# A change to a kernel

A Trainium2 kernel in Tile for eight cores. Each change is traced through the code before it is run; then its result is given, and at the end why.

## The inputs

From the reference program:

~~~python
D_MODEL = 1024
BATCH = 1
SEQ = 2048
DEPTH = 1
GRID_W = 64
CTX_LEN = 256
N_MOD = 6
H_ATTN = 8
KV_ATTN = 2
HD_ATTN = 64
GQA_GROUP = H_ATTN // KV_ATTN
ATTN_WIDTH = H_ATTN * HD_ATTN
KV_WIDTH = KV_ATTN * HD_ATTN
ROPE_THETA = 10000.0
ROPE_PAIRS_AXIS = HD_ATTN // 4
Q_BLOCK = 128
H_GDN = 4
DK_GDN = 128
DV_GDN = 128
GDN_QK = H_GDN * DK_GDN
GDN_QKV_WIDTH = H_GDN * (2 * DK_GDN + DV_GDN)
GDN_WIDTH = H_GDN * DV_GDN
GDN_CHUNK = 64
SHORT_CONV = 3
MIX_WIDTH = ATTN_WIDTH + GDN_WIDTH
IN_SPLITS = (ATTN_WIDTH, KV_WIDTH, KV_WIDTH, GDN_QKV_WIDTH, GDN_WIDTH, H_GDN, H_GDN, H_GDN, H_GDN)
IN_WIDTH = ATTN_WIDTH + 2 * KV_WIDTH + GDN_QKV_WIDTH + GDN_WIDTH + 4 * H_GDN
D_FF = 2816
FFN_CONV = 3
EPS = 1e-6
kernel_name = "hymba_style_attn_gdn_dit_block"
_drawn_inputs = setup_float32
def setup_float32(seed: int = 0) -> dict:
    key = jax.random.key(0)
    ks = jax.random.split(key, 24)
    f32 = jnp.float32
    L = DEPTH
    def normal(k, shape, scale):
        return scale * jax.random.normal(k, shape, f32)
    def gain(k, shape):
        return 1.0 + 0.05 * jax.random.normal(k, shape, f32)
    a_log = jnp.log(jax.random.uniform(ks[12], (2, L, H_GDN), f32, 1.0, 16.0))
    dt = jnp.exp(jax.random.uniform(ks[13], (2, L, H_GDN), f32, float(np.log(1e-3)), float(np.log(1e-1))))
    dt_bias = dt + jnp.log(-jnp.expm1(-dt))
    return {
        "x": normal(ks[0], (BATCH, SEQ, D_MODEL), 1.0),
        "c": normal(ks[1], (BATCH, D_MODEL), 1.0),
        "ctx": normal(ks[2], (BATCH, CTX_LEN, D_MODEL), 1.0),
        "c_ctx": normal(ks[3], (D_MODEL,), 1.0),
        "w_mod": normal(ks[4], (L, D_MODEL, N_MOD * D_MODEL), 0.5 * D_MODEL ** -0.5),
        "b_mod": normal(ks[5], (L, N_MOD * D_MODEL), 0.02),
        "norm1_g": gain(ks[6], (L, D_MODEL)),
        "w_in": normal(ks[7], (L, D_MODEL, IN_WIDTH), D_MODEL ** -0.5),
        "q_norm_g": gain(ks[8], (L, HD_ATTN)),
        "k_norm_g": gain(ks[9], (L, HD_ATTN)),
        "attn_out_g": gain(ks[10], (L, ATTN_WIDTH)),
        "conv_qkv_w": normal(ks[11], (L, SHORT_CONV, GDN_QKV_WIDTH), SHORT_CONV ** -0.5),
        "a_log_f": a_log[0],
        "a_log_b": a_log[1],
        "dt_bias_f": dt_bias[0],
        "dt_bias_b": dt_bias[1],
        "gdn_norm_g": gain(ks[14], (L, DV_GDN)),
        "w_out": normal(ks[15], (L, MIX_WIDTH, D_MODEL), MIX_WIDTH ** -0.5),
        "norm2_g": gain(ks[16], (L, D_MODEL)),
        "w_up": normal(ks[17], (L, D_MODEL, 2 * D_FF), D_MODEL ** -0.5),
        "ffn_conv_w": normal(ks[18], (L, FFN_CONV, 2 * D_FF), FFN_CONV ** -0.5),
        "ffn_conv_b": normal(ks[19], (L, 2 * D_FF), 0.02),
        "w_down": normal(ks[20], (L, D_FF, D_MODEL), D_FF ** -0.5),
        "final_norm_g": gain(ks[21], (D_MODEL,)),
    }
def setup_float32(seed=0):
    import zlib
    import numpy as np
    out = dict(_drawn_inputs(seed))
    spreads = {}
    factors = {'ctx': 5.204,
     'norm1_g': 4.635,
     'q_norm_g': 8.0,
     'k_norm_g': 8.0,
     'attn_out_g': 25.66,
     'a_log_f': 3.335,
     'gdn_norm_g': 7.881,
     'norm2_g': 3.79,
     'ffn_conv_b': 8.0}
    for name, (base, spread) in spreads.items():
        noise = np.random.default_rng([zlib.crc32(name.encode()), seed]).standard_normal(out[name].shape)
        drawn = base * np.exp(spread * noise) if base else spread * noise
        out[name] = jnp.asarray(drawn.astype(out[name].dtype))
    for name, factor in factors.items():
        out[name] = (out[name] * factor).astype(out[name].dtype)
    return out
def setup_inputs():
    return {k: jnp.asarray(v).astype(jnp.bfloat16) for k, v in setup_float32(0).items()}
~~~

## The kernel

This version passes the check below. Parts that the changes do not touch are left out, as marked.

~~~python
import numpy as np
from concourse import mybir
import concourse.bass as bass
BF = mybir.dt.bfloat16
F16 = mybir.dt.float16
F32 = mybir.dt.float32
A = mybir.ActivationFunctionType
OP = mybir.AluOpType
X = mybir.AxisListType.X
GROUPS = [list(range(8))]
AXES = ("core_a", "core_b", "hbm")
EPS = 1e-6
NH = 258
NC_ = 292
def input_shard_spec():
    return {"w_mod": (None, None, AXES), "b_mod": (None, AXES)}
def _tables():
    t = np.arange(2048)
    row = (t // 64).astype(np.float32)
    col = (t % 64).astype(np.float32)
    inv = (10000.0 ** (-np.arange(16, dtype=np.float32) / 16)).astype(np.float32)
    ang = np.concatenate([row[:, None] * inv, col[:, None] * inv], -1).astype(np.float32)
    rope = np.concatenate([np.cos(ang), np.sin(ang)], -1).astype(np.float32)
    tri = np.zeros((8, 128, 11, 128), np.float32)
    hm = np.ones((8, 128, 4), np.float32)
# ... lines 26 to 45 left out
    return rope, tri.reshape(8, 128, 1408), hm, np.eye(128, dtype=np.float32)
def kernel(tc, ins, outs):
    nc = tc.nc
    V, S, T, G = nc.vector, nc.scalar, nc.tensor, nc.gpsimd
# ... lines 50 to 55 left out
    pid = nc.sync.partition_id()
    def exchange(parts, sync, kind="rearrange", pattern="R p S f -> S p R f"):
        with tc.collective(replica_groups=GROUPS, shared_outs=sync, sems=1) as cc:
            (recv,) = cc.sems
            inc = 0
            for dst, src in parts:
                inc += cc.remote_dma_broadcast_einops(dst, src, remote_sem=recv, **{kind: pattern})
            cc.wait_inc(recv, inc, acquire=sync)
    persist = tc.sbuf_pool(name="persist", bufs=1)
    P = persist.__enter__()
# ... lines 66 to 68 left out
    AP_ = a_cm.__enter__()
    ps_cm = tc.psum_pool(name="psp", bufs=2)
    PS = ps_cm.__enter__()
    W = AP_.tile([128, 8, 2832], BF, name="W")
    h = AP_.tile([128, 8, NC_], F16, name="h")
    NS = 416
    rg = AP_.tile([128, 8, NS], F32, name="rg")
    sg32 = AP_.tile([128, 8, NS], F32, name="sg32")
    sa = AP_.tile([64, 8, 544], F16, name="sa")
    sav = AP_.tile([128, 8, 196], BF, name="sav")
    e_cm = tc.sbuf_pool(name="epool", bufs=1, side="right")
    AE = e_cm.__enter__()
    wm = AE.tile([128, 8, 768], BF, name="wm")
    xt = AE.tile([128, 3, 1024], BF, name="xt")
    prow = AE.tile([84, 128], BF, name="prow")
    warm = P.tile([128, 1], F32, name="warm")
# ... lines 85 to 88 left out
    eye = P.tile([128, 128], F32, name="eye")
# ... lines 90 to 102 left out
    NPR = r
# ... lines 104 to 119 left out
    rp = C1.tile([128, 2, 64], F32, name="rp")
    nc.sync.dma_start(out=rp[:], in_=d_rope[bass.ds(pid * 256, 256), :].rearrange("(t p) c -> p t c", p=128))
    hm = P.tile([128, 4], F32, name="hm")
    nc.sync.dma_start(out=hm[:], in_=d_hm[bass.ds(pid, 1), :, :].rearrange("o p c -> p (o c)"))
    gqk_b = C1.tile([128, 2, 64], BF, name="gqk_b")
    nc.sync.dma_start(out=gqk_b[:, 0, :], in_=ins["q_norm_g"].broadcast_to([128, 64]))
    nc.sync.dma_start(out=gqk_b[:, 1, :], in_=ins["k_norm_g"].broadcast_to([128, 64]))
    abp_b = C1.tile([128, 16], BF, name="abp_b")
# ... lines 128 to 131 left out
    tri = C1.tile([128, 11, 128], F32, name="tri")
    nc.sync.dma_start(out=tri[:], in_=d_tri[bass.ds(pid, 1), :, :].rearrange("o p (a b) -> p (o a) b", a=11))
    fgb = P.tile([128, 1024], BF, name="fgb")
    nc.sync.dma_start(out=fgb[:], in_=ins["final_norm_g"][:].unsqueeze(0).broadcast_to([128, 1024]))
    eyeb = P.tile([128, 128], BF, name="eyeb")
    eyeh = P.tile([128, 128], F16, name="eyeh")
    V.tensor_copy(eyeb[:], eye[:])
    V.tensor_copy(eyeh[:], eye[:])
    mh = P.tile([128, 32], F32, name="mh")
    V.memset(mh[:], -0.5)
    epst = P.tile([128, 1], F32, name="epst")
    V.memset(epst[:], EPS)
    onesb = P.tile([128, 128], BF, name="onesb")
    V.memset(onesb[:], 1.0 / 1024)
    ones32 = P.tile([128, 128], F32, name="ones32")
    V.memset(ones32[:], 1.0)
    one1 = P.tile([128, 1], BF, name="one1")
    V.memset(one1[:], 1.0)
    pT_ps = PS.tile([128, 84], BF, name="pT_ps", tag="hs", bufs=1)
    T.transpose(pT_ps[:, 0:NPR], prow[0:NPR, :], eyeb[0:NPR, 0:NPR])
    pT = P.tile([128, 84], F32, name="pT")
    V.tensor_copy(pT[:, 0:NPR], pT_ps[:, 0:NPR])
    sc_ = AE.tile([128, 8, 2], F16, name="sc_")
    S.activation(sc_[:].rearrange("p k w -> p w k"), pT[:, 0:16].rearrange("p (w k) -> p w k", w=2), A.Silu)
    m_ps = PS.tile([128, 6, 2], F32, name="m_ps", tag="hs", bufs=1)
# ... lines 157 to 159 left out
    mine = P.tile([128, 6, 2], F32, name="mine")
    ob = offs["b_mod"]
    V.tensor_tensor(out=mine[:], in0=m_ps[:], in1=pT[:, ob:ob + 6].unsqueeze(2).broadcast_to([128, 6, 2]), op=OP.add)
    every = P.tile([128, 48, 2], F32, name="every")
    exchange([(every[:].rearrange("p (r b) w -> p r (b w)", r=8), mine[:].rearrange("p b w -> p (b w)"))], [every[:]],
             kind="repeat", pattern="R p f -> S p R f")
    ss = AE.tile([128, 3], F32, name="ss")
    sqj = AE.tile([128, 1024], BF, name="sqj")
    V.memset(ss[:], 1.0)
    nrow = [128, 128, 36]
    xh = AE.tile([128, 3, 1024], F16, name="xh")
    rs = AE.tile([128, 3], F32, name="rs")
# ... lines 172 to 174 left out
        V.tensor_scalar(out=rs[0:n, i:i + 1], in0=ss[0:n, i:i + 1], scalar1=1.0 / 1024, scalar2=EPS, op0=OP.mult, op1=OP.add)
        G.tensor_tensor(out=rs[0:n, i:i + 1], in0=rs[0:n, i:i + 1], in1=mh[0:n, 0:1], op=OP.pow)
        V.tensor_scalar(out=xh[0:n, i, :], in0=xt[0:n, i, :], scalar1=rs[0:n, i:i + 1], scalar2=None, op0=OP.mult)
    tps = []
    for k2 in range(4):
        tp = PS.tile([128, 2, NC_], F16, name="tp", tag="g", bufs=5)
# ... lines 181 to 188 left out
    xT = P.tile([128, 8, NH], BF, name="xT")
    with tc.high_priority(offset=-250):
        for k in range(8):
            tb = PS.tile([128, 260], BF, name="tb", tag="hm", bufs=1)
# ... lines 193 to 201 left out
    a1 = P.tile([128, 8, 2], F32, name="a1")
    n1 = offs["norm1_g"]
    V.tensor_scalar(out=a1[:], in0=every[:, 8:16, :], scalar1=1.0, scalar2=None, op0=OP.add)
    V.tensor_tensor(out=a1[:], in0=a1[:], in1=pT[:, n1:n1 + 8].unsqueeze(2).broadcast_to([128, 8, 2]), op=OP.mult)
# ... lines 206 to 215 left out
    AP_ = q_cm.__enter__()
    hc4 = AP_.tile([128, 8, 4, 32], F16, name="hc4")
    V.tensor_copy(hc4[:], h[:, :, 259:291].unsqueeze(2).broadcast_to([128, 8, 4, 32]))
    V.tensor_scalar(out=h[:, :, 0:259:258], in0=h[:, :, 0:259:258], scalar1=hm[:, 0:1], scalar2=None, op0=OP.mult)
    V.tensor_scalar(out=h[:, :, 257:292:34], in0=h[:, :, 257:292:34], scalar1=hm[:, 1:2], scalar2=None, op0=OP.mult)
    gqk = C1.tile([128, 2, 64], F32, name="gqk")
    G.tensor_scalar(out=gqk[:, 0, :], in0=gqk_b[:, 0, :], scalar1=0.125, scalar2=0.0, op0=OP.mult, op1=OP.add)
    G.tensor_copy(gqk[:, 1, :], gqk_b[:, 1, :])
    rt = C1.tile([128, 2, 2, 4, 32], F32, name="rt")
# ... lines 225 to 230 left out
    ge = AP_.tile([128, 3, 3, 8], F32, name="ge")
    araw = AP_.tile([128, 3, 8], F32, name="araw")
    V.tensor_copy(ge[:, :, 2, :], abp_b[:, 0:8].unsqueeze(1).broadcast_to([128, 3, 8]))
    def project(t):
# ... lines 235 to 238 left out
        if lat:
            q_ps = PS.tile([128, 8, 64], F32, name="q_ps", tag="g", bufs=5)
            for k in range(8):
                T.matmul(q_ps[:].rearrange("p a b -> p (a b)"), lh(k), W[:, k, 0:512], start=(k == 0), stop=(k == 7))
        kv_ps = PS.tile([128, 272], F32, name="kv_ps", tag="g" if lat else "att_o", bufs=5 if lat else 1)
# ... lines 244 to 250 left out
    def finish(t, q_ps, kv_ps):
        lat = t < 2
        nt = 128 if lat else 32
        nq = 10 if lat else 2
        h0 = 10 - nq
        qk = AP_.tile([128, 10, 64], F32, name="qk", bufs=2)
        sq = AP_.tile([128, 10, 64], F32, name="sq", bufs=2)
# ... lines 258 to 261 left out
        if lat:
            S.activation(qk[:, 0:8, :], q_ps[:], A.Copy)
        S.activation(qk[:, 8:10, :], kps, A.Copy)
        st = AP_.tile([128, 10], F32, name="st", bufs=2)
        V.tensor_reduce(out=st[:, h0:10], in_=sq[:, h0:10], op=OP.add, axis=X)
        S.activation(st[:, h0:10], st[:, h0:10], A.Sqrt, bias=epst[:, 0:1], scale=1.0 / 64)
        V.reciprocal(st[:, h0:10], st[:, h0:10])
        qr = AP_.tile([128, 10, 64], F16, name="qr", bufs=2)
        stb = st[:, h0:10].unsqueeze(2).broadcast_to([128, nq, 64])
        if lat:
            m4 = AP_.tile([128, 4, 10, 32], F32, name="m4", bufs=2)
            rr = AP_.tile([128, 10, 64], F32, name="rr", bufs=2)
            for j, half in enumerate((0, 1, 1, 0)):
                eng = V if j < 3 else G
                for w, (ha, hb) in enumerate(((0, 8), (8, 10))):
                    eng.tensor_tensor(out=m4[:, j, ha:hb, :], in0=qk[:, ha:hb, 32 * half:32 * half + 32],
                                      in1=rt[:, t, w, j, :].unsqueeze(1).broadcast_to([128, hb - ha, 32]), op=OP.mult)
            V.tensor_tensor(out=rr[:, :, 0:32], in0=m4[:, 0], in1=m4[:, 1], op=OP.subtract)
            V.tensor_tensor(out=rr[:, :, 32:64], in0=m4[:, 2], in1=m4[:, 3], op=OP.add)
            V.tensor_tensor(out=qr[:], in0=rr[:], in1=stb, op=OP.mult)
        else:
            V.tensor_tensor(out=qk[:, 8:10, :], in0=qk[:, 8:10, :], in1=gqk[:, 1, :].unsqueeze(1).broadcast_to([128, 2, 64]), op=OP.mult)
            V.tensor_tensor(out=qr[:, 8:10, :], in0=qk[:, 8:10, :], in1=stb, op=OP.mult)
        if lat:
            tq = PS.tile([64, 8, 128], F16, name="tq", tag="g", bufs=5)
# ... lines 287 to 289 left out
        tk = PS.tile([64, 2, 128], F16, name="tk", tag="hm", bufs=1)
# ... lines 291 to 293 left out
        for g in range(2):
            S.activation(sa[:, 4 * g:4 * g + 4, ko:ko + nt], tk[:, g, 0:nt].unsqueeze(1).broadcast_to([64, 4, nt]), A.Copy)
    def gates_in(t, kv_ps):
        for g in range(2):
            vsrc = kv_ps[:, 128 + 64 * g:192 + 64 * g].unsqueeze(1).broadcast_to([128, 4, 64])
            vdst = savs[t][:, 4 * g:4 * g + 4, 0:64]
            if t < 2:
                S.activation(vdst, vsrc, A.Copy)
            else:
                S.activation(vdst, vsrc, A.Copy, scale=hm[:, 2:3])
        V.tensor_tensor(out=araw[:, t, :], in0=kv_ps[:, 256:264], in1=abp_b[:, 8:16], op=OP.add)
        V.tensor_scalar(out=ge[:, t, 1, :], in0=kv_ps[:, 264:272], scalar1=-1.0, scalar2=85.0, op0=OP.mult, op1=OP.min)
# ... lines 306 to 310 left out
    V.tensor_scalar(out=ge[:, :, 0, :], in0=araw[:], scalar1=-1.0, scalar2=None, op0=OP.mult)
    V.tensor_tensor(out=ge[:, :, 0, :], in0=araw[:], in1=ge[:, :, 0, :], op=OP.min)
    S.activation(ge[:], ge[:], A.Exp)
    S.activation(warm[:], ge[:, 0, 0, 0:1], A.Silu)
    ra = C1.tile([128, 8, 544], F16, name="ra")
    V.memset(ra[64:128], 0.0)
    V.memset(ra[64:65, :, 256:512], 64.0)
    rv = C1.tile([128, 8, 196], BF, name="rv")
# ... lines 319 to 321 left out
    nrm_ps = PS.tile([128, 3, 4, 2], F32, name="nrm_ps", tag="att_o", bufs=1)
    for c3 in (1, 0, 2):
        for hh in range(4):
            blk = 4 * c3 + hh
            u_ps = PS.tile([128, NC_], F32, name="u_ps", tag="g", bufs=5)
            for k in range(8):
                T.matmul(u_ps[:], W[:, k, 768 + 128 * blk:896 + 128 * blk], h[:, k, :], start=(k == 0), stop=(k == 7))
            tcv = AP_.tile([128, 290], F32, name="tcv", bufs=3)
            S.activation(tcv[:], u_ps[:, 1:291], A.Copy, scale=pT[:, cw + 12 + blk:cw + 13 + blk])
            V.scalar_tensor_tensor(out=tcv[:], in0=u_ps[:, 0:290], scalar=pT[:, cw + blk:cw + blk + 1], in1=tcv[:], op0=OP.mult, op1=OP.add)
            V.scalar_tensor_tensor(out=tcv[:], in0=u_ps[:, 2:292], scalar=pT[:, cw + 24 + blk:cw + 25 + blk], in1=tcv[:], op0=OP.mult, op1=OP.add)
            dl_ = sg[:, hh, 0:768].rearrange("p (t e) -> p t e", t=2)[:, :, 128 * c3:128 * c3 + 128]
            S.activation(dl_, tcv[:, 0:256].rearrange("p (t e) -> p t e", t=2), A.Silu)
            if c3:
                S.activation(sg[:, hh, 768 + 32 * (c3 - 1):800 + 32 * (c3 - 1)], tcv[:, 258:290], A.Silu)
            else:
                pass
        for t in range(2):
# ... lines 340 to 344 left out
        if c3 < 2:
            s4 = AP_.tile([128, 4, 3, 128], BF, name="s4")
# ... lines 347 to 349 left out
            if c3:
                v4 = sg[:, 0:4, 768:800].unsqueeze(2).broadcast_to([128, 4, 4, 32])
                V.tensor_tensor(out=s4[:, :, 2, :].rearrange("p h (a b) -> p h a b", a=4), in0=v4, in1=v4, op=OP.mult)
            for hh in range(4):
                for t in range(3 if c3 else 2):
                    T.matmul(nrm_ps[:, t, hh, 1 - c3:2 - c3], s4[:, hh, t, :], one1[:], start=True, stop=True)
                if c3 == 0:
                    T.matmul(nrm_ps[:, 2, hh, 1:2], s4[:, hh, 0, :], one1[:], start=True, stop=True)
    exchange([(rg[:], sg32[:])], [rg[:]])
    lnn = AP_.tile([128, 3, 16], F32, name="lnn")
    V.tensor_copy(lnn[:, 0, 0:4], sg[:, 0:4, 256:257].rearrange("p a b -> p (a b)"))
    V.tensor_scalar(out=lnn[:, :, 0:8], in0=ge[:, :, 0, :], scalar1=1.0, scalar2=None, op0=OP.add)
    V.tensor_scalar(out=lnn[:, :, 8:16], in0=nrm_ps[:].rearrange("p t h q -> p t (h q)"), scalar1=EPS, scalar2=None, op0=OP.add)
    S.activation(lnn[:], lnn[:], A.Ln)
    S.activation(warm[:], lnn[:, 0, 0:1], A.Exp)
    V.tensor_scalar(out=araw[:], in0=araw[:], scalar1=0.0, scalar2=None, op0=OP.max)
    gp = AP_.tile([128, 3, 8, 4], F32, name="gp")
    V.tensor_scalar(out=ge[:, :, 1, :], in0=ge[:, :, 1, :], scalar1=1.0, scalar2=None, op0=OP.add)
    V.reciprocal(gp[:, :, :, 1], ge[:, :, 1, :])
    V.tensor_tensor(out=araw[:], in0=araw[:], in1=lnn[:, :, 0:8], op=OP.add)
    V.scalar_tensor_tensor(out=gp[:, :, :, 0], in0=araw[:], scalar=-1.0, in1=ge[:, :, 2, :], op0=OP.mult, op1=OP.mult)
    for d in range(2):
        V.tensor_scalar(out=gp[:, :, 4 * d:4 * d + 4, 2:4], in0=lnn[:, :, 8:16].rearrange("p t (h q) -> p t h q", q=2), scalar1=-0.5, scalar2=None, op0=OP.mult)
    gx = C1.tile([128, 8, 12], F32, name="gx")
    gr = C1.tile([128, 8, 12], F32, name="gr")
    for t in range(2):
        V.tensor_copy(gx[:, 0:4, 4 * t:4 * t + 4], gp[:, t, 0:4])
        V.tensor_copy(gx[:, 4:8, 4 - 4 * t:8 - 4 * t], gp[:, t, 4:8])
    V.tensor_scalar(out=gx[:, :, 8:12], in0=gp[:, 2], scalar1=hm[:, 2:3], scalar2=None, op0=OP.mult)
    exchange([(gr[:], gx[:])], [gr[:]])
    dirv = pid // 4
    wk32 = C1.tile([128, 18, 192], F32, name="wk32")
    wk = wk32[:].bitcast(BF)
    rgf = rg[:].rearrange("p r e -> p (r e)")
    with nc.allow_non_contiguous_dma("chunk reorder"):
        for m in range(2):
            for kv in range(2):
# ... lines 387 to 391 left out
    kc = C1.tile([128, 256], F16, name="kc")
# ... lines 393 to 395 left out
    vc = C1.tile([128, 2, 65], BF, name="vc")
    V.memset(vc[:], 1.0)
    with nc.allow_low_precision("three of the four summands are exact zeros"):
        V.tensor_reduce(out=vc[:, :, 0:64], in_=rv[:, :, 130:194].rearrange("p (m i) e -> p m e i", m=2), op=OP.add, axis=X)
    def kblk(kb):
        if kb < 16:
            return ra[:, kb // 2, 256 + 128 * (kb % 2):384 + 128 * (kb % 2)]
        return kc[:, 128 * (kb - 16):128 * (kb - 15)]
    def vblk(kb):
        if kb < 16:
            return rv[:, kb // 2, 65 * (kb % 2):65 * (kb % 2) + 65]
        return vc[:, kb - 16, :]
    oat = C1.tile([128, 18, 64], BF, name="oat")
    V.memset(oat[:, 0:18:17, :], 0.0)
    marks = {}
    def max_units(qg):
        mc = C1.tile([128, 4], F16, name="mc", bufs=2)
        for qi in range(4):
            qt = 4 * qg + qi
            mp = C1.tile([128, 5], F32, name="mp", bufs=2)
            qap = ra[:, qt // 2, 128 * (qt % 2):128 * (qt % 2) + 128]
            for s in range(5):
                wd = 512 if s < 4 else 256
                m_ps2 = PS.tile([128, 512], F32, name="m_ps2", tag="hm", bufs=1)
                T.matmul(m_ps2[:, 0:wd], qap, ra[:, 2 * s:2 * s + 2, 256:512] if s < 4 else kc[:], start=True, stop=True)
                V.tensor_reduce(out=mp[:, s:s + 1], in_=m_ps2[:, 0:wd], op=OP.max, axis=X)
                if s == 4:
                    mx = C1.tile([128, 1], F32, name="mx", bufs=2)
                    V.tensor_reduce(out=mx[:], in_=mp[:], op=OP.max, axis=X)
                    V.tensor_scalar(out=mc[:, qi:qi + 1], in0=mx[:], scalar1=-1.0 / 64, scalar2=None, op0=OP.mult)
                yield "m"
        r_ps = PS.tile([128, 512], F32, name="r_ps", tag="hm", bufs=1)
        for qi in range(4):
            T.matmul(r_ps[64:65, 128 * qi:128 * qi + 128], mc[:, qi:qi + 1], eyeh[:], start=True, stop=True)
        V.tensor_copy(ra[64:65, 2 * qg:2 * qg + 2, 0:256], r_ps[64:65, :].rearrange("p (a b) -> p a b", a=2))
        yield "m"
    def exp_units(qg):
        o_ps2 = PS.tile([128, 4, 65], F32, name="o_ps2", tag="att_o", bufs=1)
        for kb in range(18):
            s_ps2 = PS.tile([128, 512], F32, name="s_ps2", tag="hs", bufs=1)
            T.matmul(s_ps2[:], kblk(kb), ra[:, 2 * qg:2 * qg + 2, 0:256], start=True, stop=True)
            pt = C1.tile([128, 512], BF, name="pt", bufs=4)
            S.activation(pt[:], s_ps2[:], A.Exp)
            for qi in range(4):
                T.matmul(o_ps2[:, qi, :], pt[:, 128 * qi:128 * qi + 128], vblk(kb), start=(kb == 0 and qi == 0), stop=(kb == 17 and qi == 3))
            if kb == 17:
                rec = C1.tile([128, 4], F32, name="rec", bufs=2)
                V.reciprocal(rec[:], o_ps2[:, :, 64])
                V.tensor_tensor(out=oat[:, 1 + 4 * qg:5 + 4 * qg, :], in0=o_ps2[:, :, 0:64], in1=rec[:].unsqueeze(2).broadcast_to([128, 4, 64]), op=OP.mult)
            yield "e"
    def units():
        yield from max_units(0)
        for qg in range(4):
            e = exp_units(qg)
            m = max_units(qg + 1) if qg < 3 else iter(())
            while True:
                a = next(m, None)
                if a:
                    yield a
                b = next(e, None)
                if b:
                    yield b
                if not a and not b:
                    break
    uq = units()
    def pump(n):
        for _ in range(n):
            if marks:
                with tc.issue_after(marks["gates"]), tc.issue_after(marks["ee"]):
                    next(uq, None)
            else:
                next(uq, None)
    pump(34)
    gv = C1.tile([128, 18, 4], F32, name="gv")
    gs = C1.tile([128, 2, 4], F32, name="gs")
    gd = C1.tile([128, 18, 4], F32, name="gd")
    V.tensor_reduce(out=gs[:], in_=gr[:, :, 8:12].rearrange("p (m i) e -> p m e i", m=2), op=OP.add, axis=X)
    gcp = C1.tile([128, 8, 8], F32, name="gcp")
    V.tensor_copy(gcp[:], gr[:, :, 0:8])
    V.tensor_tensor(out=gd[:, 0], in0=gs[:, 1], in1=gs[:, 0], op=OP.subtract)
    V.tensor_tensor(out=gd[:, 1], in0=gs[:, 0], in1=gs[:, 1], op=OP.subtract)
    for R in range(8):
        V.tensor_tensor(out=gd[:, 2 + 2 * R:4 + 2 * R].rearrange("p a b -> p (a b)"), in0=gcp[:, 7 - R], in1=gcp[:, R], op=OP.subtract)
    V.scalar_tensor_tensor(out=gv[:, 0:2], in0=gd[:, 0:2], scalar=hm[:, 3:4], in1=gs[:], op0=OP.mult, op1=OP.add)
    V.scalar_tensor_tensor(out=gv[:, 2:18].rearrange("p a b -> p (a b)"), in0=gd[:, 2:18].rearrange("p a b -> p (a b)"), scalar=hm[:, 3:4],
                           in1=gcp[:].rearrange("p a b -> p (a b)"), op0=OP.mult, op1=OP.add)
    zs = P.tile([128, 3, 4, 128], BF, name="zs")
    with tc.high_priority(offset=-1500):
        hz = AP_.tile([128, 8, 128], F16, name="hz")
# ... lines 485 to 487 left out
        for t in range(3):
            z_ps = PS.tile([128, 512], F32, name="z_ps", tag="g", bufs=5)
            for k in range(8):
                T.matmul(z_ps[:], h[:, k, 1 + 128 * t:129 + 128 * t] if t < 2 else hz[:, k, :], W[:, k, 2304:2816], start=(k == 0), stop=(k == 7))
            S.activation(zs[:, t].rearrange("p a b -> p (a b)"), z_ps[:], A.Copy)
    frow = AP_.tile([128, 2, 128], BF, name="frow")
    fw = ins["ffn_conv_w"][0].rearrange("j (n q) -> (j n) q", q=128)
# ... lines 495 to 497 left out
    fT = P.tile([128, 176], F32, name="fT")
    f_ps = PS.tile([128, 176], BF, name="f_ps", tag="g", bufs=5)
# ... lines 500 to 502 left out
    a2 = P.tile([128, 8], F32, name="a2")
    n2 = offs["norm2_g"]
    V.tensor_scalar(out=a2[:], in0=every[:, 32:40, 0], scalar1=1.0, scalar2=None, op0=OP.add)
    V.tensor_tensor(out=a2[:], in0=a2[:], in1=pT[:, n2:n2 + 8], op=OP.mult)
# ... lines 507 to 509 left out
    F = f_cm.__enter__()
    wupr = ins["w_up"][0].rearrange("(k p) (w n) -> p k w n", p=128, w=2)
    wog = F.tile([128, 4, 1024], BF, name="wog")
    woa = F.tile([128, 4, 1024], BF, name="woa")
# ... lines 514 to 517 left out
    agb = P.tile([128, 4], BF, name="agb")
    with nc.allow_non_contiguous_dma("tiny gain"):
        nc.sync.dma_start(out=agb[:], in_=ins["attn_out_g"][0].rearrange("(h p) -> p h", p=128))
    ag = P.tile([128, 4], F32, name="ag")
    G.tensor_copy(ag[:], agb[:])
    wups = []
    for c in range(11):
        wt = F.tile([128, 8, 2, 256], BF, name="wup", bufs=5)
        wups.append(wt)
        if c < 5:
            G.tensor_copy(wt[:, 0, :, 0:1], wk[:, 17, 0:1].unsqueeze(1).broadcast_to([128, 2, 1]))
        for w in range(2):
            nc.sync.dma_start(out=wt[:, :, w, :], in_=wupr[:, :, w, 256 * c:256 * c + 256])
    cpool_cm = tc.sbuf_pool(name="cpool", bufs=1, reuse_waits="tile")
    C = cpool_cm.__enter__()
    lvl = C.tile([128, 8, 128], BF, name="lvl")
    G.tensor_copy(lvl[:], tri[:, 3:11, :])
    mskb = C.tile([128, 4, 128], BF, name="mskb")
    for j in range(4):
        G.tensor_copy(mskb[:, j, :], tri[:, 1, :])
    strb = C.tile([128, 128], BF, name="strb")
    V.tensor_copy(strb[:], tri[:, 2, :])
    gc_ps = PS.tile([128, 64], F32, name="gc_ps", tag="g", bufs=5)
    gcol = C.tile([128, 18], F32, name="gcol")
    V.tensor_copy(gcol[:], gv[:, :, 0])
    T.matmul(gc_ps[:, 0:18], tri[:, 0, :], gcol[:], start=True, stop=True)
    T.matmul(gc_ps[:, 18:36], ones32[:], gcol[:], start=True, stop=True)
    gc = C.tile([128, 36], F32, name="gc")
    V.tensor_copy(gc[:], gc_ps[:, 0:36])
    gck = C.tile([128, 18], F32, name="gck")
    V.tensor_tensor(out=gck[:], in0=gc[:, 0:18], in1=gv[:, :, 2], op=OP.subtract)
    be = gv[:, :, 1]
    ee = C.tile([128, 6, 18], F32, name="ee")
    V.tensor_tensor(out=ee[:, 0], in0=gc[:, 0:18], in1=gv[:, :, 2], op=OP.add)
    V.tensor_tensor(out=ee[:, 1], in0=gc[:, 18:36], in1=gck[:], op=OP.subtract)
    V.tensor_copy(ee[:, 2], gc[:, 18:36])
    V.tensor_copy(ee[:, 3], gv[:, :, 2])
    V.tensor_tensor(out=ee[:, 4], in0=gc[:, 0:18], in1=gv[:, :, 3], op=OP.add)
    V.tensor_copy(ee[:, 5], gv[:, :, 3])
    marks["ee"] = S.activation(ee[:], ee[:], A.Exp).ins
    V.tensor_scalar(out=ee[:, 4:6], in0=ee[:, 4:6], scalar1=float(128 ** -0.5), scalar2=None, op0=OP.mult)
    V.tensor_tensor(out=ee[:, 0], in0=ee[:, 0], in1=be, op=OP.mult)
    marks["gates"] = V.tensor_tensor(out=ee[:, 3], in0=ee[:, 3], in1=be, op=OP.mult).ins
    beg, kd, dl, ber, eq, rq = (ee[:, j] for j in range(6))
    kbg = C.tile([128, 18, 128], BF, name="kbg")
    kdc = C.tile([128, 18, 128], BF, name="kdc")
    vb = C.tile([128, 18, 128], BF, name="vb")
    wT = C.tile([128, 18, 128], BF, name="wT")
    u = C.tile([128, 18, 128], BF, name="u")
    iT = C.tile([128, 16, 128], BF, name="iT")
    ogt = C.tile([128, 18, 128], BF, name="ogt")
    V.memset(ogt[:, 0:18:17, :], 0.0)
    ogf = ogt[:].rearrange("p a b -> p (a b)")
    Sf = C.tile([128, 128], F32, name="Sf")
    V.memset(Sf[:], 0.0)
    Sb0 = C.tile([128, 128], BF, name="Sb", bufs=3)
    V.memset(Sb0[:], 0.0)
    state = {"Sb": Sb0}
    def gtile(dt=F32, name="gps"):
        return PS.tile([128, 4, 128], dt, name=name, tag="g", bufs=5)
    Am = C.tile([128, 18, 128], BF, name="Am")
    At = C.tile([128, 18, 128], BF, name="At")
    Dm = C.tile([128, 18, 128], BF, name="Dm")
    XY0 = {}
    Rps = {}
    def decay_a(g0, gn):
        R_ps = gtile(name="R_ps")
        for j in range(gn):
            T.matmul(R_ps[:, j, :], gck[:, g0 + j:g0 + j + 1].broadcast_to([128, 128]), eye[:], start=(j == 0), stop=False)
        T.matmul(R_ps[:, 0:gn, :], eyeb[:], mskb[:, 0:gn, :], start=False, stop=True)
        for j in range(gn):
            S.activation(Dm[:, g0 + j, :], R_ps[:, j, :], A.Exp, scale=-1.0, bias=gc[:, g0 + j:g0 + j + 1])
    def decay_b(g0, gn):
        sl = slice(g0, g0 + gn)
        E = G if g0 >= 8 else V
        Ds = C.tile([128, 4, 128], BF, name="Ds", bufs=3)
        E.tensor_tensor(out=Ds[:, 0:gn, :], in0=Dm[:, sl, :], in1=strb[:].unsqueeze(1).broadcast_to([128, gn, 128]), op=OP.mult)
        kk_ps = gtile(name="kk_ps")
        for j in range(gn):
            T.matmul(kk_ps[:, j, :], wk[:, g0 + j, 128:256], wk[:, g0 + j, 128:256], start=True, stop=True)
        for j in range(gn):
            n = g0 + j
            V.scalar_tensor_tensor(out=Am[:, n, :], in0=kk_ps[:, j, :], scalar=ber[:, n:n + 1], in1=Ds[:, j, :], op0=OP.mult, op1=OP.mult)
        E.tensor_tensor(out=Am[:, sl, :], in0=Am[:, sl, :], in1=eyeb[:].unsqueeze(1).broadcast_to([128, gn, 128]), op=OP.add)
    def decay_c(g0, gn):
        sl = slice(g0, g0 + gn)
        E = G if g0 >= 8 else V
        at_ps = gtile(BF, "at_ps")
        for j in range(gn):
            T.transpose(at_ps[:, j, :], Am[:, g0 + j, :], eyeb[:])
        S.activation(At[:, sl, :], at_ps[:, 0:gn, :], A.Copy)
        XY = C.tile([128, 2, 4, 128], BF, name="XY", bufs=8)
        E.tensor_tensor(out=XY[:, 0, 0:gn, :], in0=Am[:, sl, :], in1=lvl[:, 0, :].unsqueeze(1).broadcast_to([128, gn, 128]), op=OP.mult)
        E.tensor_tensor(out=XY[:, 1, 0:gn, :], in0=At[:, sl, :], in1=lvl[:, 7, :].unsqueeze(1).broadcast_to([128, gn, 128]), op=OP.mult)
        return XY
    def level_a(g0, gn, lev, XY):
        b_ps = gtile(name="b_ps")
        for j in range(gn):
            T.matmul(b_ps[:, j, :], At[:, g0 + j, :], XY[:, 0, j, :], start=True, stop=True)
        Rm = C.tile([128, 4, 128], BF, name="Rm", bufs=3)
        V.tensor_tensor(out=Rm[:, 0:gn, :], in0=b_ps[:, 0:gn, :], in1=lvl[:, lev, :].unsqueeze(1).broadcast_to([128, gn, 128]), op=OP.mult)
        return Rm
    def level_b(g0, gn, lev, XY, Rm):
        XY2 = C.tile([128, 2, 4, 128], BF, name="XY", bufs=8)
        for w in range(1 if lev == 6 else 0, 2):
            xy_ps = gtile(name="xy_ps")
            for j in range(gn):
                if w:
                    T.matmul(xy_ps[:, j, :], Rm[:, j, :], XY[:, 1, j, :], start=True, stop=True)
                else:
                    T.matmul(xy_ps[:, j, :], XY[:, 1, j, :], Rm[:, j, :], start=True, stop=True)
            S.activation(XY2[:, w, 0:gn, :], xy_ps[:, 0:gn, :], A.Copy)
        return XY2
    def stage_out(g0, gn, XY):
        Y = XY[:, 1]
        lq = max(g0, 2)
        nq = g0 + gn - lq
        w_ps = gtile(name="w_ps")
        for j in range(gn):
            T.matmul(w_ps[:, j, :], kbg[:, g0 + j, :], Y[:, j, :], start=True, stop=True)
        S.activation(wT[:, g0:g0 + gn, :], w_ps[:, 0:gn, :], A.Copy)
        u_ps2 = gtile(name="u_ps2")
        for j in range(gn):
            T.matmul(u_ps2[:, j, :], Y[:, j, :], vb[:, g0 + j, :], start=True, stop=True)
        S.activation(u[:, g0:g0 + gn, :], u_ps2[:, 0:gn, :], A.Copy)
    def stage_kv(g0, gn):
        kt_ps = gtile(BF, "kt_ps")
        for j in range(gn):
            T.transpose(kt_ps[:, j, :], wk[:, g0 + j, 128:256], eyeb[:])
        for j in range(gn):
            n = g0 + j
            S.activation(kdc[:, n, :], kt_ps[:, j, :], A.Copy, scale=kd[:, n:n + 1])
        V.tensor_tensor(out=kbg[:, g0:g0 + gn, :], in0=kt_ps[:, 0:gn, :], in1=beg[:, g0:g0 + gn].unsqueeze(2).broadcast_to([128, gn, 128]), op=OP.mult)
        vt_ps = gtile(BF, "vt_ps")
        for j in range(gn):
            T.transpose(vt_ps[:, j, :], wk[:, g0 + j, 256:384], eyeb[:])
        for j in range(gn):
            n = g0 + j
            S.activation(vb[:, n, :], vt_ps[:, j, :], A.Copy, scale=gv[:, n, 1:2])
    def stage_intra(g0, gn):
        lq = max(g0, 2)
        nq = g0 + gn - lq
        qk_ps = gtile(name="qk_ps")
        for j in range(nq):
            T.matmul(qk_ps[:, j, :], wk[:, lq + j, 0:128], wk[:, lq + j, 128:256], start=True, stop=True)
        it = C.tile([128, 4, 128], BF, name="it", bufs=2)
        V.tensor_tensor(out=it[:, 0:nq, :], in0=qk_ps[:, 0:nq, :], in1=Dm[:, lq:g0 + gn, :], op=OP.mult)
        it_ps = gtile(BF, "it_ps")
        for j in range(nq):
            T.transpose(it_ps[:, j, :], it[:, j, :], eyeb[:])
        S.activation(iT[:, lq - 2:lq - 2 + nq, :], it_ps[:, 0:nq, :], A.Copy)
    def scan(g0, gn):
        for n in range(g0, g0 + gn):
            Sb = state["Sb"]
            s_ps = PS.tile([128, 2, 128], F32, name="s_ps", tag="g", bufs=5)
            vn = C.tile([128, 128], BF, name="vn", bufs=3)
            T.matmul(s_ps[:, 0, :], wT[:, n, :], Sb[:], start=True, stop=True)
            V.tensor_tensor(out=vn[:], in0=u[:, n, :], in1=s_ps[:, 0, :], op=OP.subtract)
            if n < 17:
                T.matmul(s_ps[:, 1, :], kdc[:, n, :], vn[:], start=True, stop=True)
                Sb2 = C.tile([128, 128], BF, name="Sb", bufs=3)
                V.scalar_tensor_tensor(out=Sb2[:], in0=Sf[:], scalar=dl[:, n:n + 1], in1=s_ps[:, 1, :], op0=OP.mult, op1=OP.add)
                V.scalar_tensor_tensor(out=Sf[:], in0=Sf[:], scalar=dl[:, n:n + 1], in1=s_ps[:, 1, :], op0=OP.mult, op1=OP.add)
                state["Sb"] = Sb2
            if n >= 2:
                oo_ps = PS.tile([128, 2, 128], F32, name="oo_ps", tag="g", bufs=5)
                T.matmul(oo_ps[:, 0, :], wk[:, n, 0:128], Sb[:], start=True, stop=True)
                T.matmul(oo_ps[:, 1, :], iT[:, n - 2, :], vn[:], start=True, stop=True)
                o1 = C.tile([128, 128], F32, name="o1", bufs=2)
                S.activation(o1[:], oo_ps[:, 0, :], A.Copy, scale=eq[:, n:n + 1])
                owk = C.tile([128, 128], BF, name="owk", bufs=4)
                V.scalar_tensor_tensor(out=owk[:], in0=oo_ps[:, 1, :], scalar=rq[:, n:n + 1], in1=o1[:], op0=OP.mult, op1=OP.add)
                m = n - 2
                nc.sync.dma_start(out=ogf[:, bass.ds(dirv * (128 * (15 - 2 * m)) + 128 + 128 * m, 128)], in_=owk[:])
            pump(2)
    groups = [(0, 4), (4, 4), (8, 4), (12, 4), (16, 2)]
    for g in groups[0:3]:
        decay_a(*g)
    XYs = {}
    for i, g in enumerate(groups):
        decay_b(*g)
        if i + 3 < 5:
            decay_a(*groups[i + 3])
        pump(1)
        XYs[g] = decay_c(*g)
        pump(1)
    work = [(lev, g) for lev in range(1, 7) for g in groups]
    rm = {}
    for i in range(len(work) + 1):
        if i < len(work):
            lev, g = work[i]
            rm[g] = level_a(*g, lev, XYs[g])
        if i > 0:
            lev, g = work[i - 1]
            XYs[g] = level_b(*g, lev, XYs[g], rm[g])
            pump(2)
            if lev == 2:
                stage_kv(*g)
                pump(2)
            if lev == 4:
                stage_intra(*g)
                pump(2)
    for g in groups:
        stage_out(*g, XYs[g])
        scan(*g)
    pump(1000)
    g2r = P.tile([128, 1024], F32, name="g2r")
    dg = P.tile([128, 128], F32, name="dg")
    for hf in range(2):
        g_ps = PS.tile([128, 512], F32, name="g_ps", tag="g", bufs=5)
        for b in range(4):
            V.tensor_scalar(out=dg[:], in0=eye[:], scalar1=every[:, 40 + 4 * hf + b, 0:1], scalar2=None, op0=OP.mult)
            T.matmul(g_ps[:, 128 * b:128 * b + 128], ones32[:], dg[:], start=True, stop=True)
        V.tensor_copy(g2r[:, 512 * hf:512 * hf + 512], g_ps[:])
    S.activation(warm[:], oat[:, 16, 0:1], A.Silu)
    zf = zs[:].rearrange("p a b c -> p (a b c)")
    S.activation(zf, zf, A.Silu)
    S.activation(warm[:], zs[:, 0, 0, 0:1], A.Square)
    S.activation(warm[:], warm[:], A.Sqrt)
    ao = P.tile([128, 8, 3, 64], BF, name="ao")
    go = P.tile([128, 8, 3, 128], BF, name="go")
    V.memset(ao[:, :, 2, :], 0.0)
    V.memset(go[:, :, 2, :], 0.0)
    def out_exchange(dst, src):
        e = src.shape[2]
        exchange([(dst[:, :, 0:2, :].rearrange("p r t e -> p r (t e)"), src[:, 1:17, :].rearrange("p (s t) e -> p s (t e)", t=2)),
                  (dst[127:128, :, 2, :], src[127:128, 0:16:2, :]),
                  (dst[0:1, :, 2, :], src[0:1, 3:18:2, :])], [dst[:]])
# ... lines 746 to 751 left out
    D_ = d_cm.__enter__()
    dps_cm = tc.psum_pool(name="dps", bufs=2)
    DP = dps_cm.__enter__()
    def rsqrt(t, src, scale):
        S.activation(t, src, A.Sqrt, bias=epst[:, 0:1], scale=scale)
        V.reciprocal(t, t)
    he = P.tile([128, 2], BF, name="he")
    V.tensor_copy(he[:, 0:1], eyeb[:, 127:128])
    V.tensor_copy(he[:, 1:2], eyeb[:, 0:1])
    def to_channel(dst, blk, rs, gain, ev):
        dgs = D_.tile([128, 2, 128], BF, name="dgs", bufs=4)
        dgh = D_.tile([128, 2], BF, name="dgh", bufs=4)
        for t in range(2):
            V.tensor_scalar(out=dgs[:, t, :], in0=eyeb[:], scalar1=rs[t], scalar2=None, op0=OP.mult)
        V.tensor_scalar(out=dgh[:], in0=he[:], scalar1=rs[2], scalar2=None, op0=OP.mult)
        ps = DP.tile([128, NH], F32, name="tr_ps", tag="mm", bufs=5)
        for t in range(2):
            T.matmul(ps[:, 1 + 128 * t:129 + 128 * t], blk(t), dgs[:, t, :], start=True, stop=True)
        T.matmul(ps[:, 0:258:257], blk(2), dgh[:], start=True, stop=True)
        if ev:
            V.tensor_scalar(out=dst, in0=ps[:], scalar1=gain, scalar2=None, op0=OP.mult)
        else:
            S.activation(dst, ps[:], A.Copy, scale=gain)
    og = D_.tile([128, 4, 3, 128], BF, name="og")
    sG = D_.tile([128, 4, 3], F32, name="sG")
    zg = D_.tile([128, 4, 3, 128], BF, name="zg")
    mgT = D_.tile([128, 4, NH], BF, name="mgT")
    gj = D_.tile([128, 128], BF, name="gj")
    gsq = D_.tile([128, 2, 3, 128], BF, name="gsq")
    for hp in range(2):
        hs = slice(2 * hp, 2 * hp + 2)
        V.tensor_tensor(out=og[:, hs], in0=go[:, hs], in1=go[:, 4 + 2 * hp:6 + 2 * hp], op=OP.add)
    for hh in range(2):
        for t in range(3):
            S.activation(gj[:], og[:, hh, t, :], A.Square, accum_out=sG[:, hh, t:t + 1])
    V.tensor_tensor(out=gsq[:], in0=og[:, 2:4], in1=og[:, 2:4], op=OP.mult)
    V.tensor_reduce(out=sG[:, 2:4, :], in_=gsq[:], op=OP.add, axis=X)
    V.tensor_tensor(out=zg[:], in0=og[:], in1=zs[:].rearrange("p t h e -> p h t e"), op=OP.mult)
# ... lines 790 to 793 left out
    sA = D_.tile([128, 3], F32, name="sA")
    asq = D_.tile([128, 8, 64], BF, name="asq")
    oaT = D_.tile([128, 4, NH], BF, name="oaT")
# ... lines 797 to 799 left out
    aoc = D_.tile([128, 3, 8, 64], BF, name="aoc")
# ... lines 801 to 803 left out
    wdn = D_.tile([128, 22, 1024], BF, name="wdn")
    wdr = ins["w_down"][0].rearrange("(j p) n -> p j n", p=128)
    for j in range(0, 22, 4):
        e = min(j + 4, 22)
        G.tensor_copy(wdn[:, j:e, 0:1], ao[:, 0, 0, 0:1].unsqueeze(1).broadcast_to([128, e - j, 1]))
        nc.sync.dma_start(out=wdn[:, j:e, :], in_=wdr[:, j:e, :])
    x1 = D_.tile([128, 8, NH], F32, name="x1")
    n2_ps = DP.tile([128, 8, 3], F32, name="n2_ps", tag="st")
    for db in range(8):
        p_ps = DP.tile([128, NH], F32, name="p_ps", tag="mm", bufs=5)
# ... lines 814 to 817 left out
        V.scalar_tensor_tensor(out=x1[:, db, :], in0=p_ps[:], scalar=every[:, 16 + db, 0:1], in1=xT[:, db, :], op0=OP.mult, op1=OP.add)
        xs = D_.tile([128, NH], BF, name="xs", bufs=2)
        S.activation(xs[:], x1[:, db, :], A.Square)
        T.matmul(n2_ps[:, db, 0:1], xs[:, 1:129], one1[:], start=True, stop=True)
        T.matmul(n2_ps[:, db, 1:2], xs[:, 129:257], one1[:], start=True, stop=True)
        T.matmul(n2_ps[0:2, db, 2:3], xs[:, 0:258:257], one1[:], start=True, stop=True)
    n2c = D_.tile([128, 3], F32, name="n2c")
    V.memset(n2c[:], 1.0)
    V.tensor_reduce(out=n2c[:, 0:2], in_=n2_ps[:, :, 0:2].rearrange("p d c -> p c d"), op=OP.add, axis=X)
    V.tensor_reduce(out=n2c[0:2, 2:3], in_=n2_ps[0:2, :, 2:3].rearrange("p d c -> p c d"), op=OP.add, axis=X)
    rsqrt(n2c[:], n2c[:], 1.0 / 1024)
    S.activation(warm[:], n2c[:, 0:1], A.Silu)
    r2 = DP.tile([128, NH], F32, name="r2", tag="st")
    for t in range(2):
        T.matmul(r2[:, 1 + 128 * t:129 + 128 * t], n2c[:, t:t + 1].broadcast_to([128, 128]), eye[:], start=True, stop=True)
    T.matmul(r2[:, 0:258:257], n2c[0:2, 2:3].broadcast_to([2, 128]), eye[0:2, 0:2], start=True, stop=True)
    h2 = D_.tile([128, 8, NH], F16, name="h2")
    for db in range(8):
        tn = D_.tile([128, NH], F32, name="tn", bufs=4)
        V.tensor_tensor(out=tn[:], in0=x1[:, db, :], in1=r2[:], op=OP.mult)
        if db % 2:
            G.tensor_scalar(out=h2[:, db, :], in0=tn[:], scalar1=a2[:, db:db + 1], scalar2=every[:, 24 + db, 0:1], op0=OP.mult, op1=OP.add)
        else:
            S.activation(h2[:, db, :], tn[:], A.Identity, scale=a2[:, db:db + 1], bias=every[:, 24 + db, 0:1])
    V.tensor_scalar(out=h2[:, :, 0], in0=h2[:, :, 0], scalar1=hm[:, 0:1], scalar2=None, op0=OP.mult)
    V.tensor_scalar(out=h2[:, :, 257], in0=h2[:, :, 257], scalar1=hm[:, 1:2], scalar2=None, op0=OP.mult)
    act = D_.tile([128, 22, 256], BF, name="act")
    for j in range(22):
        wt = wups[j // 2]
        us = []
        for w in range(2):
            blk = j + 22 * w
            p_ps = DP.tile([128, NH], F32, name="p_ps", tag="mm", bufs=5)
            for k in range(8):
                T.matmul(p_ps[:], wt[:, k, w, 128 * (j % 2):128 * (j % 2) + 128], h2[:, k, :], start=(k == 0), stop=(k == 7))
            uu = D_.tile([128, 256], F32, name=f"uu{w}", bufs=2)
            S.activation(uu[:], p_ps[:, 1:257], A.Identity, scale=fT[:, 44 + blk:45 + blk], bias=fT[:, 132 + blk:133 + blk])
            V.scalar_tensor_tensor(out=uu[:], in0=p_ps[:, 0:256], scalar=fT[:, blk:blk + 1], in1=uu[:], op0=OP.mult, op1=OP.add)
            V.scalar_tensor_tensor(out=uu[:], in0=p_ps[:, 2:258], scalar=fT[:, 88 + blk:89 + blk], in1=uu[:], op0=OP.mult, op1=OP.add)
            us.append(uu)
        sgt = D_.tile([128, 256], BF, name="sgt", bufs=2)
        S.activation(sgt[:], us[0][:], A.Silu)
        G.tensor_tensor(out=act[:, j, :], in0=sgt[:], in1=us[1][:], op=OP.mult)
    eye2 = D_.tile([128, 128], F32, name="eye2")
    V.tensor_copy(eye2[:, 0:1], act[:, 1, 0:1])
    V.tensor_copy(eye2[:], eye[:])
    x1t = D_.tile([128, 2, 1024], F32, name="x1t")
    for t in range(2):
        for hf in range(2):
            xp = DP.tile([128, 512], F32, name="xp", tag="st")
            for b in range(4):
                T.transpose(xp[:, 128 * b:128 * b + 128], x1[:, 4 * hf + b, 1 + 128 * t:129 + 128 * t], eye2[:])
            S.activation(x1t[:, t, 512 * hf:512 * hf + 512], xp[:], A.Copy)
    f_cm.__exit__(None, None, None)
    y_cm = tc.sbuf_pool(name="ypool", bufs=1, side="right", reuse_waits="tile")
    Yp = y_cm.__enter__()
    s3 = D_.tile([128, 2, 2], F32, name="s3")
    r3 = D_.tile([128, 2], F32, name="r3")
    x2 = Yp.tile([128, 2, 1024], F32, name="x2")
    ysb = Yp.tile([128, 2, 1024], BF, name="ysb")
    yall = [Yp.tile([128, 8, 1024], BF, name=f"yall{t}") for t in range(2)]
    for t in range(2):
        for hf in range(2):
            sl = slice(512 * hf, 512 * hf + 512)
            p_ps = DP.tile([128, 512], F32, name="p_ps", tag="mm", bufs=5)
            for j in range(22):
                T.matmul(p_ps[:], act[:, j, 128 * t:128 * t + 128], wdn[:, j, sl], start=(j == 0), stop=(j == 21))
            V.tensor_tensor(out=x2[:, t, sl], in0=p_ps[:], in1=g2r[:, sl], op=OP.mult)
            V.tensor_tensor(out=x2[:, t, sl], in0=x2[:, t, sl], in1=x1t[:, t, sl], op=OP.add)
            xsq = D_.tile([128, 512], BF, name="xsq", bufs=2)
            S.activation(xsq[:], x2[:, t, sl], A.Square, accum_out=s3[:, t, hf:hf + 1])
        V.tensor_tensor(out=r3[:, t:t + 1], in0=s3[:, t, 0:1], in1=s3[:, t, 1:2], op=OP.add)
        V.tensor_scalar(out=r3[:, t:t + 1], in0=r3[:, t:t + 1], scalar1=1.0 / 1024, scalar2=EPS, op0=OP.mult, op1=OP.add)
        G.tensor_tensor(out=r3[:, t:t + 1], in0=r3[:, t:t + 1], in1=mh[:, 0:1], op=OP.pow)
# ... lines 892 to 902 left out
~~~

## The check

Each version is built for the chip and then run in the instruction-level simulator with its race detector on. The run must end, and the outputs must be finite and agree with the reference within bounds. A version can fail by a data race, a semaphore race, a deadlock, NaN or inf, wrong values, a read of memory that it has not written, or a refusal by the build. The simulator fills memory that was never written with NaN and refuses most reads of bytes that still belong to an earlier tile. Tile gives a tile its slot at its first write; tiles of one tag take their slots in the order in which the code first writes them, while other ready work may be reordered; a deadlock over slots is found when the kernel is built.

## Change 1, to the kernel above

~~~diff
--- before.py
+++ after.py
@@ -416,7 +416,7 @@
             qap = ra[:, qt // 2, 128 * (qt % 2):128 * (qt % 2) + 128]
             for s in range(5):
                 wd = 512 if s < 4 else 256
-                m_ps2 = PS.tile([128, 512], F32, name="m_ps2", tag="hm", bufs=1)
+                m_ps2 = PS.tile([128, 512], F32, name="m_ps2", **(dict(tag="g", bufs=5) if qg == 0 else dict(tag="hm", bufs=1)))
                 T.matmul(m_ps2[:, 0:wd], qap, ra[:, 2 * s:2 * s + 2, 256:512] if s < 4 else kc[:], start=True, stop=True)
                 V.tensor_reduce(out=mp[:, s:s + 1], in_=m_ps2[:, 0:wd], op=OP.max, axis=X)
                 if s == 4:
@@ -443,29 +443,22 @@
                 V.reciprocal(rec[:], o_ps2[:, :, 64])
                 V.tensor_tensor(out=oat[:, 1 + 4 * qg:5 + 4 * qg, :], in0=o_ps2[:, :, 0:64], in1=rec[:].unsqueeze(2).broadcast_to([128, 4, 64]), op=OP.mult)
             yield "e"
-    def units():
-        yield from max_units(0)
+    def chain_m():
         for qg in range(4):
-            e = exp_units(qg)
-            m = max_units(qg + 1) if qg < 3 else iter(())
-            while True:
-                a = next(m, None)
-                if a:
-                    yield a
-                b = next(e, None)
-                if b:
-                    yield b
-                if not a and not b:
-                    break
-    uq = units()
-    def pump(n):
-        for _ in range(n):
-            if marks:
-                with tc.issue_after(marks["gates"]), tc.issue_after(marks["ee"]):
-                    next(uq, None)
-            else:
-                next(uq, None)
-    pump(34)
+            yield from max_units(qg)
+    def chain_e():
+        for qg in range(4):
+            yield from exp_units(qg)
+    um, ue = chain_m(), chain_e()
+    def pump(nm, ne=0):
+        for u_, n in ((um, nm), (ue, ne)):
+            for _ in range(n):
+                if marks:
+                    with tc.issue_after(marks["gates"]), tc.issue_after(marks["ee"]):
+                        next(u_, None)
+                else:
+                    next(u_, None)
+    pump(21)
     gv = C1.tile([128, 18, 4], F32, name="gv")
     gs = C1.tile([128, 2, 4], F32, name="gs")
     gd = C1.tile([128, 18, 4], F32, name="gd")
@@ -641,19 +634,20 @@
             T.matmul(u_ps2[:, j, :], Y[:, j, :], vb[:, g0 + j, :], start=True, stop=True)
         S.activation(u[:, g0:g0 + gn, :], u_ps2[:, 0:gn, :], A.Copy)
     def stage_kv(g0, gn):
+        sl = slice(g0, g0 + gn)
         kt_ps = gtile(BF, "kt_ps")
         for j in range(gn):
             T.transpose(kt_ps[:, j, :], wk[:, g0 + j, 128:256], eyeb[:])
-        for j in range(gn):
-            n = g0 + j
-            S.activation(kdc[:, n, :], kt_ps[:, j, :], A.Copy, scale=kd[:, n:n + 1])
-        V.tensor_tensor(out=kbg[:, g0:g0 + gn, :], in0=kt_ps[:, 0:gn, :], in1=beg[:, g0:g0 + gn].unsqueeze(2).broadcast_to([128, gn, 128]), op=OP.mult)
+        kt = C.tile([128, 4, 128], BF, name="kt", bufs=2)
+        S.activation(kt[:, 0:gn, :], kt_ps[:, 0:gn, :], A.Copy)
+        G.tensor_tensor(out=kbg[:, sl, :], in0=kt[:, 0:gn, :], in1=beg[:, sl].unsqueeze(2).broadcast_to([128, gn, 128]), op=OP.mult)
         vt_ps = gtile(BF, "vt_ps")
         for j in range(gn):
             T.transpose(vt_ps[:, j, :], wk[:, g0 + j, 256:384], eyeb[:])
-        for j in range(gn):
-            n = g0 + j
-            S.activation(vb[:, n, :], vt_ps[:, j, :], A.Copy, scale=gv[:, n, 1:2])
+        vt = C.tile([128, 4, 128], BF, name="vt", bufs=2)
+        S.activation(vt[:, 0:gn, :], vt_ps[:, 0:gn, :], A.Copy)
+        G.tensor_tensor(out=vb[:, sl, :], in0=vt[:, 0:gn, :], in1=be[:, sl].unsqueeze(2).broadcast_to([128, gn, 128]), op=OP.mult)
+        G.tensor_tensor(out=kdc[:, sl, :], in0=kt[:, 0:gn, :], in1=kd[:, sl].unsqueeze(2).broadcast_to([128, gn, 128]), op=OP.mult)
     def stage_intra(g0, gn):
         lq = max(g0, 2)
         nq = g0 + gn - lq
@@ -689,7 +683,7 @@
                 V.scalar_tensor_tensor(out=owk[:], in0=oo_ps[:, 1, :], scalar=rq[:, n:n + 1], in1=o1[:], op0=OP.mult, op1=OP.add)
                 m = n - 2
                 nc.sync.dma_start(out=ogf[:, bass.ds(dirv * (128 * (15 - 2 * m)) + 128 + 128 * m, 128)], in_=owk[:])
-            pump(2)
+            pump(1, 2)
     groups = [(0, 4), (4, 4), (8, 4), (12, 4), (16, 2)]
     for g in groups[0:3]:
         decay_a(*g)
@@ -698,9 +692,9 @@
         decay_b(*g)
         if i + 3 < 5:
             decay_a(*groups[i + 3])
-        pump(1)
+        pump(0, 1)
         XYs[g] = decay_c(*g)
-        pump(1)
+        pump(1, 1)
     work = [(lev, g) for lev in range(1, 7) for g in groups]
     rm = {}
     for i in range(len(work) + 1):
@@ -710,17 +704,17 @@
         if i > 0:
             lev, g = work[i - 1]
             XYs[g] = level_b(*g, lev, XYs[g], rm[g])
-            pump(2)
+            pump(1, i % 5 == 0)
             if lev == 2:
                 stage_kv(*g)
-                pump(2)
             if lev == 4:
                 stage_intra(*g)
-                pump(2)
     for g in groups:
         stage_out(*g, XYs[g])
         scan(*g)
-    pump(1000)
+    pump(0, 18)
+    pump(100)
+    pump(0, 100)
     g2r = P.tile([128, 1024], F32, name="g2r")
     dg = P.tile([128, 128], F32, name="dg")
     for hf in range(2):
~~~

### Trace

1. The diff, hunk by hunk:
 - Hunk 1: `m_ps2` of `max_units(0)` moves from PSUM tag `hm` (1 slot) to `g` (5 slots). The later `qg` stay on `hm`.
 - Hunk 2: the single generator `units()` becomes two, `um` (the max units) and `ue` (the exp units). `pump(nm, ne)` runs `nm` of the first, then `ne` of the second. `pump(34)` becomes `pump(21)`.
 - Hunk 3: `stage_kv` gains SBUF tiles `kt` and `vt` (2 slots each) and makes `kbg`, `vb` and `kdc` on GpSimd.
 - Hunks 4 to 6: new counts are `pump(1, 2)` per scan step, `pump(0, 1)` and `pump(1, 1)` per decay group, `pump(1, i % 5 == 0)` per work item, and a tail of `pump(0, 18)`, `pump(100)`, `pump(0, 100)`.

2. Hunk 1. `m_ps2` is 512 fp32, one 2 KiB bank. The tags add up to `g` 5 + `hs` 1 + `hm` 1 + `att_o` 1 = 8 banks, as before. Can 20 tiles of `max_units(0)` block the 5 slots? Each is written by one matmul and read by one `V.tensor_reduce` right after, so each slot comes free without any later tile. The next `g` users are `z_ps`, `f_ps` and `gc_ps`. `r_ps` stays on `hm`, where its four matmuls are drained by one `V.tensor_copy`. No cycle.

3. Hunk 2, units per generator. `max_units(qg)` yields 4 × 5 = 20 times, then once more after `V.tensor_copy(ra[64:65, 2 * qg:2 * qg + 2, 0:256], ...)`, so 21 each and 84 in all. The row for `qg` is written in max unit 21(qg+1): 21, 42, 63, 84. `exp_units(qg)` yields 18 times, so the first matmuls of the four groups are exp units 1, 19, 37 and 55, of 72.
 With `T.matmul(s_ps2[:], kblk(kb), ra[:, 2 * qg:2 * qg + 2, 0:256], ...)`, an exp unit reads row 64. The old `units()` ran all of `max_units(qg + 1)` before leaving group `qg`, because its inner loop ended only when both were exhausted. The two chains now keep that order only by the counts.

4. Counts by hand, as (max, exp):
 - After `pump(21)`: (21, 0). The row for group 0 is written.
 - The decay loop has 5 trips, each adding 1 max and 2 exp: (26, 10). Group 0 is legal, since 26 ≥ 21.
 - The work loop has i = 1..30, each adding 1 max. The bool is true at i = 5, 10, 15, 20, 25, 30, and `range(True)` is one trip: (56, 16).
 - The scan has 4+4+4+4+2 = 18 steps; at step s the counts are (56+s, 16+2s), with max pumped first. Exp unit 19 comes at s = 2 with max 58 ≥ 42. Exp unit 37 comes at s = 11 with max 67 ≥ 63. The end is (74, 52).

5. The tail. Does `pump(0, 18)` stay inside group 2? It takes exp units 53 to 70. Units 53 and 54 are kb 16 and 17 of group 2. Units 55 to 70 are kb 0 to 15 of group 3, while only 74 max units exist. The row of group 3 is written in max unit 84, which is emitted by the following `pump(100)`. So 16 score matmuls of group 3 precede in program order the write that they need. Tile builds its dependencies from that order: the row write becomes a write after those reads and waits for them. No reordering can supply the value.

6. What do those reads see? `V.memset(ra[64:128], 0.0)` has written row 64, so the bytes are defined and this is no read of unwritten memory. `V.memset(ra[64:65, :, 256:512], 64.0)` puts 64 on the key side, so the row contributes 64 × (-max/64) = -max. With zero in the row the scores go to `S.activation(pt[:], s_ps2[:], A.Exp)` without the maximum subtracted.

7. Are the scores small enough for that? `q_norm_g` and `k_norm_g` carry factor 8, and `gqk` scales the query gain by 0.125. After the norm, query elements are about 1 and key elements about 8 over 64 dims, so scores spread with a deviation near 64. Fp32 exp overflows near 88.7, about 1.4 deviations. Some 8 percent of 512 × 2048 scores per core exceed it, so inf in `pt` is certain.
 `pt` times `vblk(kb)` then sums inf of both signs, and the ones column of `vblk` gives an inf denominator. `V.reciprocal` makes it 0, and inf × 0 in `oat` is NaN. kb 16 and 17, emitted after the row write, only add to the same accumulation.

8. Does a slot deadlock come earlier at build? Group 3 holds `o_ps2` (`att_o`) open during `pump(100)`. The remaining max units use only `hm`, `mc`, `mp` and `mx`, and of the exp units the row write waits only for those already emitted. Those drain through `hs` and `pt`, needing nothing from max units. No cycle. The `issue_after` edges still point back to the gate and `ee` instructions, emitted before any marked pump.

9. Hunk 3. GpSimd may not touch PSUM, as the Trainium skill states; the new GpSimd operations read `kt`, `vt`, `be`, `beg` and `kd`, all SBUF, and the PSUM reads are by `S.activation`. `kt` is written before `kbg` and `kdc` read it; the readers of all three outputs, `stage_out` and `scan`, come later. For (16, 2) every slice is `0:gn`. The semaphores are Tile's.

10. Space: `kt` and `vt` add 4 × 1024 = 4096 bytes. Printed tiles, padded to 32 bytes, give about P 26816, C1 43744, F 57344 and C 82400 with the addition: about 210300 bytes against about 208 KiB (about 212,800). That fits by about 2.5 KB. Left-out lines may hold further tiles, so the build's refusal for space is not wholly excluded.

11. Weighing. The count at `pump(0, 18)` is certain on every schedule: group 3 exponentiates unshifted scores for 16 of its 18 key blocks and overflows. The bytes are initialised and ordered, so neither a race nor an unwritten read comes first. The lesser possibility is space at build. The forecast is inf from the exp, then NaN in `oat`.

Verdict before the run: it produces NaN or inf (chance of passing: 3 in 100).

### Result

The version produced NaN or inf.

~~~text
concourse.bass_interp.WorkerFailure: Worker process crashed during simulation: 1 (exit code 1), 2 (exit code 1), 3 (exit code 1), 4 (exit code 1), 5 (exit code 1), 6 (exit code 1), 7 (exit code 1), 8 (exit code 1)
Worker 1 raised bass_rust.NonfiniteError: dt.float32@s_ps2_2883_set:[[512, 128], [1, 512]]_acted has 5486 nonfinite elements, 8.3709716796875%
(The other workers' errors are in this exception's `raised`, and on stderr.)
~~~

## Trying a fix

Step 5 found this, with the counts of steps 3 and 4. The overflowing tensor `s_ps2_2883` is [512, 128] after the exp, and its 5486 nonfinite elements, 8.37 percent, match step 7's estimate. The repair must place max unit 84 before exp unit 55; `pump(0, 18)` is the only count that breaks this.

~~~diff
--- before.py
+++ after.py
@@ -713,5 +713,5 @@
         stage_out(*g, XYs[g])
         scan(*g)
-    pump(0, 18)
+    pump(0, 2)
     pump(100)
     pump(0, 100)
~~~

From (74, 52), `pump(0, 2)` ends group 2 at exp unit 54, `pump(100)` emits max units 75 to 84 with the last row write, and `pump(0, 100)` then takes exp units 55 to 72. No tile or byte is added, and `o_ps2` of group 2 is drained before group 3 needs `att_o`. What remains is a fault after the attention that the inf hid, or a bound missed; `stage_kv` only copies bf16 transposes exactly, so both seem small. Chance of passing: 93 in 100.

The patched version passed the check.

The run confirms the order from `pump(0, 2)` on; the patched version was not run on a chip. It cures the fault but gives up emitting exp units 55 to 70 before max units 75 to 84. The message's `[512, 128]` is no tensor shape: it is a step and a count, for 128 rows of 512. "`stage_kv` only copies" is false: GpSimd then scales `kt` and `vt`. No run tested hunk 3 alone. The other printed counts keep the order.

## Why change 1 failed

Deciding rule: Tile orders a read after a write only when the write is emitted first. The older `units()` finished `max_units(qg + 1)` before leaving group `qg`, so every row was written before its group began, whatever the pump counts were.

On a chip (not run) the same emitted order would give inf in `pt`, and inf times the zero reciprocal gives NaN in `oat`. The printed code therefore shows real harm.

The trace in hindsight. The forecast was right. Step 5 decided it, on the counts of step 4, (74, 52); steps 6 and 7 gave the arithmetic. Step 10's figure of 82400 for `C` is 64 bytes low, since its printed tiles give 82464. Step 9's "every slice is `0:gn`" holds only for the slices of `kt`, `vt` and the PSUM tiles; the slices of `kbg`, `vb`, `kdc` and their scales are `sl`, which is 16 to 18 for (16, 2).

Both versions built, and the patched version passed, so the doubts of step 8 (slot deadlock) and step 10 (space) are settled. Step 10's printed tiles recount to 210368 bytes, about 2,500 below the limit of about 212,800; its total left out any tiles in the left-out lines, as it said. Step 7's gain estimate rested partly on the left-out rope-table lines, and the message bears it out.

To carry over. When one interleaved generator is split into two pumped by counts, run the counts to the end, tail included, and check that each group's producer unit is emitted before its first consumer. A buffer that was memset earlier hides the mistake as a defined but wrong value.
